# A change to a kernel

A Trainium2 kernel in raw Bass. Each change is traced through the code before it is run; then its result is given, and at the end why.

## The inputs

From the reference program:

~~~python
D_MODEL = 1024
BATCH = 1
SEQ = 256
DEPTH = 1
HEAD_DIM = 64
ROPE_THETA = 500000.0
LN_EPS = 1e-5
NSA_HEADS = 8
NSA_KV_HEADS = 2
CMP_LEN = 32
CMP_STRIDE = 16
CMP_HIDDEN = 128
SEL_BLOCK = 64
SEL_COUNT = 16
WINDOW = 512
NSA_Q_CHUNK = 64
FORCE_BONUS = 1e4
DSA_HEADS = 4
IDX_HEADS = 8
IDX_DIM = 32
DSA_TOPK_MAX = 256
DSA_Q_CHUNK = 128
MEM_HEADS = 4
MEM_LEN = 256
PEER_HEADS = 8
PEER_N_KEYS = 128
PEER_KEY_DIM = 256
PEER_TOPK = 16
PEER_CHUNK = 128
PEER_N_EXPERTS = PEER_N_KEYS * PEER_N_KEYS
DEEPNORM_ALPHA = (2.0 * DEPTH) ** 0.25
DEEPNORM_BETA = (8.0 * DEPTH) ** -0.25
IN_SPLITS = (
    NSA_HEADS * HEAD_DIM,
    6 * NSA_KV_HEADS * HEAD_DIM,
    3 * NSA_HEADS,
    DSA_HEADS * HEAD_DIM,
    2 * HEAD_DIM,
    IDX_HEADS * IDX_DIM,
    IDX_DIM,
    IDX_HEADS,
    MEM_HEADS * HEAD_DIM,
)
IN_WIDTH = sum(IN_SPLITS)
kernel_name = 'hybrid_nsa_dsa_mem_peer_deepnorm'
_drawn_inputs = setup_inputs
def setup_inputs(seed: int = 0) -> dict:
    key = jax.random.key(seed)
    ks = jax.random.split(key, 24)
    f32 = jnp.float32
    d = HEAD_DIM
    nrm = lambda k, shape, s: jax.random.normal(k, shape, f32) * s
    x = nrm(ks[0], (BATCH, SEQ, D_MODEL), 1.0)
    mem = nrm(ks[1], (BATCH, MEM_LEN, D_MODEL), 1.0)
    start = jax.random.randint(ks[2], (BATCH, 1), 0, 2048)
    positions = (start + jnp.arange(SEQ)[None, :]).astype(jnp.int32)
    half = PEER_KEY_DIM // 2
    return {
        'x': x,
        'mem': mem,
        'positions': positions,
        'w_in': nrm(ks[3], (DEPTH, D_MODEL, IN_WIDTH), D_MODEL ** -0.5),
        'nsa_pe_k': nrm(ks[4], (DEPTH, CMP_LEN, d), 0.1),
        'nsa_pe_v': nrm(ks[5], (DEPTH, CMP_LEN, d), 0.1),
        'nsa_cmp_w1_k': nrm(ks[6], (DEPTH, CMP_LEN * d, CMP_HIDDEN), (CMP_LEN * d) ** -0.5),
        'nsa_cmp_w2_k': nrm(ks[7], (DEPTH, CMP_HIDDEN, d), CMP_HIDDEN ** -0.5),
        'nsa_cmp_w1_v': nrm(ks[8], (DEPTH, CMP_LEN * d, CMP_HIDDEN), (CMP_LEN * d) ** -0.5),
        'nsa_cmp_w2_v': nrm(ks[9], (DEPTH, CMP_HIDDEN, d), CMP_HIDDEN ** -0.5),
        'w_mem_kv': nrm(ks[10], (DEPTH, D_MODEL, 2 * MEM_HEADS * d), D_MODEL ** -0.5),
        'w_out': nrm(ks[11], (DEPTH, D_MODEL, D_MODEL), D_MODEL ** -0.5 * DEEPNORM_BETA),
        'ln1_g': 1.0 + nrm(ks[12], (DEPTH, D_MODEL), 0.02),
        'ln1_b': nrm(ks[13], (DEPTH, D_MODEL), 0.02),
        'peer_w_query': nrm(ks[14], (DEPTH, D_MODEL, PEER_HEADS * PEER_KEY_DIM), D_MODEL ** -0.5),
        'peer_sub_keys_1': nrm(ks[15], (DEPTH, PEER_N_KEYS, half), half ** -0.5),
        'peer_sub_keys_2': nrm(ks[16], (DEPTH, PEER_N_KEYS, half), half ** -0.5),
        'peer_u': nrm(ks[17], (DEPTH, PEER_N_EXPERTS, D_MODEL), D_MODEL ** -0.5),
        'peer_v': nrm(ks[18], (DEPTH, PEER_N_EXPERTS, D_MODEL), DEEPNORM_BETA),
        'ln2_g': 1.0 + nrm(ks[19], (DEPTH, D_MODEL), 0.02),
        'ln2_b': nrm(ks[20], (DEPTH, D_MODEL), 0.02),
    }
def setup_inputs(seed=0):
    import zlib
    import numpy as np
    out = dict(_drawn_inputs(seed))
    spreads = {}
    factors = {'nsa_pe_k': 6.483, 'ln2_g': 2.842, 'ln2_b': 2.949}
    for name, (base, spread) in spreads.items():
        noise = np.random.default_rng([zlib.crc32(name.encode()), seed]).standard_normal(out[name].shape)
        drawn = base * np.exp(spread * noise) if base else spread * noise
        out[name] = jnp.asarray(drawn.astype(out[name].dtype))
    for name, factor in factors.items():
        out[name] = (out[name] * factor).astype(out[name].dtype)
    return out
~~~

## The kernel

This version passes the check below. Parts that the changes do not touch are left out, as marked.

~~~python
from contextlib import ExitStack
from itertools import chain
import numpy as np
import concourse.bass as bass
import concourse.mybir as mybir
F32 = mybir.dt.float32
F32R = mybir.dt.float32r
I32 = mybir.dt.int32
U32 = mybir.dt.uint32
ALU = mybir.AluOpType
ACT = mybir.ActivationFunctionType
AX_X = mybir.AxisListType.X
P = 128
D = 1024
S = 256
T = S // P
KD = D // P
HD = 64
SCALE = HD ** -0.5
# ... lines 20 to 25 left out
PH = 8
# ... lines 27 to 37 left out
POOL_HOT = 2
# ... lines 39 to 70 left out
K_ID, K_IOTA, K_TRI, K_CB, K_FREQ = 0, 128, 256, 512, 512 + T * NC
# ... lines 72 to 81 left out
    for at, half in ((0, 8), (8, 4)):
# ... lines 83 to 87 left out
A_X = A_TT + SLOTS * S
A_PT = A_X + 1024
A_CX = A_PT + 1024
# ... lines 91 to 98 left out
RING = 7
# ... lines 100 to 104 left out
A_END = A_EQ + PH * HK * (NLEAD + NCAND)
# ... lines 106 to 108 left out
UNITS = ([(0, kind, g, ALL4) for kind in ("sel", "win") for g in range(2)]
         + [(0, "dsa", 0, EVEN), (0, "dsa", 0, ODD)]
         + [(1, "sel", g, hs) for g in range(2) for hs in PAIRS] + [(1, "win", 0, hs) for hs in PAIRS]
         + [(0, "mem", 0, EVEN), (0, "mem", 0, ODD)]
         + [(1, "win", 1, hs) for hs in PAIRS]
         + [(1, "dsa", 0, EVEN), (1, "dsa", 0, ODD), (1, "mem", 0, EVEN), (1, "mem", 0, ODD)])
NU = len(UNITS)
FIRST1 = 6
MEM0 = 12
DSA1 = 16
TURNS = ([("u", u) for u in range(15)] + [("o", 0, 1), ("u", 15), ("u", 16), ("o", 0, 0)]
         + [("u", u) for u in range(17, NU)] + [("x", 0, 0), ("x", 0, 1)]
         + [("o", 1, 0), ("o", 1, 1), ("x", 1, 0), ("x", 1, 1)])
FIRST_HI = (22, 23, 26)
def peer_layer_kernel(nc, x, xT, memT, positions, w_tok, w_memq, w_memk, w_memv, w1k, w1v, w2k, w2v, peT,
                      w_out, ln1, wq, subk, uT, pv, ln2, consts, out):
    with ExitStack() as ctx:
        def sb(name, shape, dt=F32):
            return ctx.enter_context(nc.sbuf_tensor(name, shape, dt))
        def sem(name):
            return ctx.enter_context(nc.semaphore(name))
        arena = sb("arena", [P, A_ALL])
        slab_at = nc.sbuf_base
        slab = sb("slab", [P, 4 * 4096 + 128])
# ... lines 133 to 136 left out
        x1hl = nc.alloc_sbuf_tensor_at("x1hl", [P, KD, 2, S], F32R, offset=slab_at + 4 * 12416)
        xs = sb("xs", [P, T, D])
# ... lines 139 to 142 left out
        oh = slab[:, 4096:6144].rearrange("p (b a q n) -> p b a q n", b=2, a=2, q=4)
# ... lines 144 to 150 left out
        ps = ctx.enter_context(nc.psum_tensor("ps", [P, 8, 512], F32))
# ... lines 152 to 157 left out
        def small(n):
            at[0] += n
            assert at[0] <= 8320 - 6144 - K_ALL
            return sm[:, at[0] - n:at[0]]
        posf = small(T)
        ang = small(T * 12).rearrange("p (t f) -> p t f", t=T)
        turns = small(T * 12).rearrange("p (t f) -> p t f", t=T)
        cosv = small(T * 12).rearrange("p (t f) -> p t f", t=T)
        sinv = small(T * 12).rearrange("p (t f) -> p t f", t=T)
        gate = small(T * 24).rearrange("p (t h b) -> p t h b", t=T, b=3)
        iw = small(T * 8).rearrange("p (t h) -> p t h", t=T)
        kcbd = small(32)
        bnst1 = small(T * 12).rearrange("p (t a n) -> p t a n", t=T, a=2)
        mean1 = small(T * 2).rearrange("p (t n) -> p t n", t=T)
# ... lines 172 to 179 stand in the diff
        w2k_sb = gel[:, 1, 0:P]
        w2v_sb = gel[:, 1, P:P + HD]
        qT = gel[:, 0, :].rearrange("p (b t) -> p b t", b=2)
        subk_sb = small(2 * P).rearrange("p (a n) -> p a n", a=2)
# ... lines 184 to 187 left out
        ring = ar(A_RING, RING * 1024).rearrange("p (b n) -> p b n", b=RING)
# ... lines 189 to 204 left out
        TT = ar(A_TT, SLOTS * S).rearrange("p (s t) -> p s t", s=SLOTS)
        xb = [ar(A_X, 512), ar(A_X + 512, 512), ar(A_X2, 512)]
# ... lines 207 to 209 left out
        ocs = [oh[:, 1 - t, :, :, :].rearrange("p a b c -> p (a b c)") for t in range(T)]
        ghk = ar(A_CX, 32)
        ghv = ar(A_CX + 32, 256).rearrange("p (g j b) -> p g j b", g=2, j=4)
        vbd = ar(A_CX + 288, 512).rearrange("p (g j n) -> p g j n", g=2, j=4)
# ... lines 214 to 221 stand in the diff
        IX = ar(A_V + 512, 512).bitcast(U32).rearrange("p (t b k) -> p t b k", t=T, b=2 * PH)
        IF = ar(A_R, 256).rearrange("p (b k) -> p b k", b=2 * PH)
        cand = ar(A_R + 256, PH * NCAND).rearrange("p (h c) -> p h c", h=PH)
        cande = ar(A_R + 656, PH * NCAND).rearrange("p (h c) -> p h c", h=PH)
        tv = ar(A_R + 1056, 128).rearrange("p (h k) -> p h k", h=PH)
        ti = ar(A_R + 1184, 128).bitcast(U32).rearrange("p (h k) -> p h k", h=PH)
        tf = ar(A_R + 1312, 128).rearrange("p (h k) -> p h k", h=PH)
        gs = ar(A_R + 1440, 16)
        ex = ar(A_EX, 768).rearrange("p (t a s) -> p t a s", t=T, a=3)
        te = ar(A_EX + 768, 256).rearrange("p (t h k) -> p t h k", t=T, h=PH)
        eq = [ar(A_EQ, PH * HK * NLEAD), ar(A_EQ + PH * HK * NLEAD, PH * HK * NCAND)]
# ... lines 233 to 238 left out
        l_const, l_pos, l_pe, l_x = sem("l_const"), sem("l_pos"), sem("l_pe"), sem("l_x")
        l_mT, l_wmk, l_wmv, l_wmq = (sem(n) for n in ("l_mT", "l_wmk", "l_wmv", "l_wmq"))
        l_w = [sem(f"l_wtok{n}") for n in range(len(CHUNKS))]
        l_first = [sem(f"l_first{k}") for k in range(KD // 2)]
        l_w1, l_w2, l_wo, l_ln1 = sem("l_w1"), sem("l_w2"), sem("l_wo"), sem("l_ln1")
        l_ring = [sem(f"l_ring{b}") for b in range(RING)]
        l_sk, l_ln2 = sem("l_sk"), sem("l_ln2")
        pe_proj, h_saved = sem("pe_proj"), sem("h_saved")
        pe_memp, mem_saved = sem("pe_memp"), sem("mem_saved")
        dve_chain = sem("dve_chain")
        ang_ready, trig = sem("ang_ready"), sem("trig")
        roped = sem("roped")
        gate_exp = sem("gate_exp")
        pe_tr, tr_saved = sem("pe_tr"), sem("tr_saved")
        flat_ready, pe_hid, hid_act = sem("flat_ready"), sem("pe_hid"), sem("hid_act")
# ... lines 254 to 263 stand in the diff
        topped = sem("topped")
        g_shift, g_exp, route_ready = sem("g_shift"), sem("g_exp"), sem("route_ready")
        pe_rT, rT_saved = sem("pe_rT"), sem("rT_saved")
        n2_ready, oh2_ready = sem("n2_ready"), sem("oh2_ready")
        hot_dist, oh3_ready = sem("hot_dist"), sem("oh3_ready")
        oh_ready, pe_g = sem("oh_ready"), sem("pe_g")
        u_in = [sem(f"u_in{b}") for b in range(UR)]
        v_in = [sem(f"v_in{b}") for b in range(VR)]
        u_hi, u_lo, v_hi, v_lo = sem("u_hi"), sem("u_lo"), sem("v_hi"), sem("v_lo")
        pe_h, gelu_done, pre_gated, gated = sem("pe_h"), sem("gelu_done"), sem("pre_gated"), sem("gated")
        ones_low, ones_high, ones_mid, one_ready = (sem(n) for n in ("ones_low", "ones_high", "ones_mid", "one_ready"))
        a_hi, a_lo, pe_y = sem("a_hi"), sem("a_lo"), sem("pe_y")
        pe_tail, var2, root2 = sem("pe_tail"), sem("var2"), sem("root2")
# ... lines 277 to 282 stand in the diff
            return oh[:, g % 2]
        def gate_bank(g):
            return (2, 3, 6, 7)[g % GB]
# ... lines 286 to 297 left out
        def _(sp):
            for k in range(0, KD, 2):
                sp.dma_start(xT_sb[:, k:k + 2, :], xT[:, k:k + 2, :]).then_inc(l_first[k // 2], 16)
                sp.dma_start(w_t[:, k:k + 2, 0:512], w_tok[:, k:k + 2, 0:512]).then_inc(l_first[k // 2], 16)
            for n, (c0, w) in list(enumerate(CHUNKS))[1:]:
                sp.dma_start(w_t[:, :, c0:c0 + w], w_tok[:, :, c0:c0 + w]).then_inc(l_w[n], 16)
            sp.dma_start(w_mq, w_memq).then_inc(l_wmq, 16)
            sp.dma_start(memT_sb, memT).then_inc(l_mT, 16)
            sp.dma_start(w_mk, w_memk).then_inc(l_wmk, 16)
# ... lines 307 to 313 stand in the diff
                if j >= RING:
                    sp.wait_ge(pe_q, j - RING + 1)
                sp.dma_start(ring[:, j % RING, :], wq[j % (2 * PH)]).then_inc(l_ring[j % RING], 16)
            def load_u(c):
                if c >= UR:
                    sp.wait_ge(pe_h, c - UR + 1)
                sp.dma_start(u_raw(c), uT[c]).then_inc(u_in[c % UR], 16)
            for j in range(RING - 2):
                load_query(j)
# ... lines 323 to 329 stand in the diff
            for c in (0, 1, 4, 5):
                load_u(c)
            for j in range(22, 28):
                load_query(j)
            sp.wait_ge(topped, 1)
            for c in (2, 3):
                load_u(c)
            for j in range(28, 4 * PH):
                load_query(j)
            for c in range(UR, NK):
                load_u(c)
            for c in range(NK):
                if c == 0:
                    sp.wait_ge(pe_g, GN)
                elif 4 <= c < VR:
                    sp.wait_ge(pe_h, (NK - 1, NK, NK - 5, NK - 4)[c - 4])
                elif c >= VR:
                    sp.wait_ge(pe_y, c - VR + 1)
                sp.dma_start(raw[:, v_slot(c), :], pv[c]).then_inc(v_in[c % VR], 16)
            for t in range(T):
                for half in range(2):
                    cs = slice(half * 512, (half + 1) * 512)
                    sp.wait_ge(y_ready, 2 * t + half + 1)
                    sp.dma_start(out[t * P:(t + 1) * P, cs], xs[:, t, cs]).then_inc(stored, 16)
            sp.wait_ge(stored, 32 * T)
        @block.gpsimd
        def _(pool):
# ... lines 357 to 363 left out
            pool.wait_ge(q_saved, 4 * PH)
# ... lines 365 to 369 left out
            def onehots(g):
# ... lines 371 to 374 left out
                for q in range(POOL_HOT):
                    ins = nc.gpsimd.tensor_scalar(hot(g)[:, 0, q, :], iota, n2[:, g % 2, q:q + 1], None, ALU.is_equal)
                ins.then_inc(oh2_ready, 1)
# ... lines 378 to 388 left out
        def _(pe):
            def mm(o, lhsT, rhs, start, stop):
                return nc.tensor.matmul(o, lhsT, rhs, start=start, stop=stop, skip_group_check=True)
# ... lines 392 to 475 left out
            def compress_hidden():
                pe.wait_ge(l_w1, 32)
                for a in range(2):
                    pe.wait_ge(flat_ready, a + 1)
                    for l in range(LP):
                        last = mm(ps[:, 3, 32 * a:32 * a + 2 * NC], w1[:, a, l, :],
# ... lines 482 to 485 left out
            def compress_kv():
                pe.wait_ge(l_w2, 32)
                pe.wait_ge(hid_act, 3)
                mm(ps[:, 3, 64:64 + 2 * NC], w2k_sb, ghk[:, 0:2 * NC], True, True)
                for g in range(2):
                    last = mm(ps[:, 3, 128 + g * HD:128 + (g + 1) * HD],
                              ghv[:, g, :, :].rearrange("p j b -> p (j b)"), w2v_sb, False, True)
                last.then_inc(pe_kv, 1)
            def cmp_scores(t):
# ... lines 495 to 501 stand in the diff
            def cmp_turn(t):
                pe.wait_ge(cp_ready, t + 1)
                for g in range(2):
                    last = nc.tensor.transpose(ps[:, 3, 256 + g * P:256 + (g + 1) * P],
                                               pcp[:, 4 * g:4 * g + 4, :].rearrange("p h b -> p (h b)"), ident)
                last.then_inc(pe_cT, 1)
# ... lines 508 to 517 stand in the diff
                if u == 0:
                    pe.wait_ge(relu_done, 4)
                elif k == "mem":
                    pe.wait_ge(mem_saved, 4)
                elif u == FIRST1:
                    pe.wait_ge(tr_saved, 6)
                if u >= 2:
                    if UNITS[u - 2][1] == "mem":
                        pe.wait_ge(exp_done, u - 1)
                    else:
                        pe.wait_ge(neg_ready, u - 1)
                q0, q1 = t * P, (t + 1) * P
                for i, j in enumerate(heads):
                    if k in ("sel", "win"):
                        r = slice(64 * g, 64 * g + 64)
                        ops = (TT[r, NQ + j, q0:q1], TT[r, KS if k == "sel" else KW, 0:w])
                    elif k == "dsa":
                        r = slice(64 * (j % 2), 64 * (j % 2) + 64)
                        ops = (TT[r, DQ + j // 2, q0:q1], TT[r, KDD, 0:w])
                    else:
                        r = slice(64 * (j % 2), 64 * (j % 2) + 64)
                        ops = (mq[r, 0, j // 2, q0:q1], mq[r, 1, j // 2, :])
                    last = mm(ps[:, u % 2, i * w:(i + 1) * w], *ops, i == 0, True)
                last.then_inc(pe_s, 1)
# ... lines 542 to 548 stand in the diff
                last.then_inc(pe_pT, 1)
            def outputs(u):
                t, k, g, heads = UNITS[u]
                nb = width(t, k) // P
# ... lines 553 to 562 stand in the diff
                            v = h[:, b, C_VS + g * HD:C_VS + (g + 1) * HD]
                        elif k == "win":
                            v = h[:, b, C_VW + g * HD:C_VW + (g + 1) * HD]
                        elif k == "dsa":
                            v = h[:, b, C_VD:C_VD + HD]
                        else:
                            v = mq[:, 2, b, j * HD:(j + 1) * HD]
                        if k in ("sel", "win"):
                            o = ps[:, 6, (4 * g + j) * HD:(4 * g + j + 1) * HD]
# ... lines 572 to 585 stand in the diff
                                               ocs[t][:, (4 * part + i) * P:(4 * part + i + 1) * P], ident)
                last.then_inc(pe_pT, 1)
            def mix(t):
                parts = (1, 0) if t == 0 else (0, 1)
# ... lines 590 to 592 left out
                else:
                    pe.wait_ge(exp_done, NU)
                for part in parts:
                    pe.wait_ge(pT_saved, nth("o", t, part) + 1)
                    for half in range(2):
                        for k in range(4 * part, 4 * part + 4):
                            first, final = (part, k % 4) == (parts[0], 0), (part, k % 4) == (parts[1], 3)
                            last = mm(ps[:, 4 * (1 - t) + half, :], oT[t][:, k * P:(k + 1) * P],
                                      w_o[:, k, half * 512:(half + 1) * 512], first, final)
                            if final:
                                last.then_inc(pe_mix, 1)
                            yield
            def turn_x1(t):
                pe.wait_ge(x1_ready, t + 1)
                for part in range(2):
                    pe.wait_ge(pT_saved, nth("x", t, part))
                    for i in range(4):
                        last = nc.tensor.transpose(ps[:, 2, i * P:(i + 1) * P],
                                                   xs[:, t, (4 * part + i) * P:(4 * part + i + 1) * P], ident)
                    last.then_inc(pe_pT, 1)
            def subkey_scores(j):
                pe.wait_ge(q_saved, j + 1)
                if j >= 1:
                    pe.wait_ge(sk_saved, j)
                mm(ps[:, 3, 0:P], qT[:, j % 2, :], subk_sb[:, j % 2, :], True, True).then_inc(pe_sk, 1)
            def query(j):
# ... lines 619 to 625 stand in the diff
                if j >= 2:
                    pe.wait_ge(q_saved, j - 1)
                for k in range(KD):
                    last = mm(ps[:, 4 + j % 2, 0:P], ring[:, j % RING, k * P:(k + 1) * P], x1T[t][:, k, :],
                              k == 0, k == KD - 1)
                last.then_inc(pe_q, 1)
                if j >= 1:
                    subkey_scores(j - 1)
# ... lines 634 to 666 left out
            for u in range(FIRST1, NU):
# ... lines 668 to 698 left out
                if u == 12:
                    cmp_scores(0)
                if u == 16:
                    cmp_scores(1)
                if u == 17:
                    advance(mix0, 4)
            turn_x1(0)
            query(0)
            turn_out(1, 0)
            query(1)
            turn_out(1, 1)
            for _ in mix(1):
                pass
            for j in range(2, 2 * PH):
                query(j)
            turn_x1(1)
            for j in range(2 * PH, 4 * PH):
                query(j)
            subkey_scores(4 * PH - 1)
            def expert_in(c):
# ... lines 719 to 721 left out
                for k in range(KD):
                    ks = slice(k * P, (k + 1) * P)
                    ws = ((hi[:, c % UH, ks], 0), (hi[:, c % UH, ks], 1), (u_rest_of(c)[:, ks], 0))
                    for m, (w, part) in enumerate(ws):
                        last = mm(ps[:, c % 2, 0:S], w, x1hl[:, k, part, :], k == 0 and m == 0,
# ... lines 727 to 775 left out
        def _(act):
# ... lines 777 to 779 left out
            def save_projection(t, n):
# ... lines 781 to 783 left out
                nc.scalar.copy(h[:, t, c0:c0 + w], ps[:, 4 + i % 2, 0:w]).then_inc(h_saved, 1)
# ... lines 785 to 788 left out
            def save_memory(m):
                act.wait_ge(pe_memp, m + 1)
                nc.scalar.copy(mq[:, m // 2, m % 2, :], ps[:, 4 + m % 2, 0:S]).then_inc(mem_saved, 1)
            def save_tokens(t, q):
                act.wait_ge(pe_tr, t * 4 + q + 1)
                v = ps[:, q if t == 0 else 3, :].rearrange("p (s n) -> p s n", s=4)
                if q < 3:
                    nc.scalar.copy(TT[:, 4 * q:4 * q + 4, t * P:(t + 1) * P], v).then_inc(tr_saved, 1)
                else:
                    nc.scalar.copy(TT[0:64, 12:16, t * P:(t + 1) * P], v[0:64])
                    if t == 0:
                        nc.scalar.copy(TT[64:128, 12:16, 0:P - 1], v[64:128, :, 1:P]).then_inc(tr_saved, 1)
                    else:
                        nc.scalar.copy(TT[64:128, 12:16, P - 1:2 * P - 1], v[64:128]).then_inc(tr_saved, 1)
# ... lines 803 to 808 left out
            def compress_gelu():
# ... lines 810 to 812 left out
                for g in range(2):
                    nc.scalar.activation(ghv[:, g, :, 0:NC],
                                         ps[:, 3, 32 + g * NC:32 + (g + 1) * NC].unsqueeze(1).to_broadcast([P, 4, NC]),
                                         ACT.Gelu).then_inc(hid_act, 1)
            def cmp_exp(t):
                act.wait_ge(cx_ready, t + 1)
                nc.scalar.activation(pc, pc, ACT.Exp, scale=SCALE).then_inc(cx_exp, 1)
            def save_cmp(t):
                act.wait_ge(pe_cT, t + 1)
                nc.scalar.copy(pcT[:, t, :, :], ps[:, 3, 256:512].rearrange("p (g s) -> p g s", g=2)
                               ).then_inc(cT_saved, 1)
            def exps(u):
                t, k, g, heads = UNITS[u]
                w = width(t, k)
                act.wait_ge(neg_ready, u + 1)
                for i in range(len(heads)):
# ... lines 829 to 835 stand in the diff
                n = len(heads) * width(t, k)
                act.wait_ge(pe_pT, nth("u", u) + 1)
# ... lines 838 to 846 stand in the diff
            def root(t):
                act.wait_ge(var1, t + 1)
                nc.scalar.activation(lnst[:, t, 4:5], mean1[:, t, 1:2], ACT.Sqrt, bias=lnst[:, t, 7:8]).then_inc(root1, 1)
            def save_x1_turn(t):
                for part in range(2):
                    act.wait_ge(pe_pT, nth("x", t, part) + 1)
                    nc.scalar.copy(x1T[t][:, 4 * part:4 * part + 4, :],
                                   ps[:, 2, :].rearrange("p (k n) -> p k n", k=4)).then_inc(pT_saved, 1)
            def save_scores(j):
                act.wait_ge(pe_sk, j + 1)
                nc.scalar.copy(sc[j // (2 * PH)][:, j % (2 * PH), :], ps[:, 3, 0:P]).then_inc(sk_saved, 1)
            def save_query(j):
                act.wait_ge(pe_q, j + 1)
                if j >= 2:
                    act.wait_ge(pe_sk, j - 1)
                nc.scalar.copy(qT[:, j % 2, :], ps[:, 4 + j % 2, 0:P]).then_inc(q_saved, 1)
                if j >= 1:
                    save_scores(j - 1)
            def u_split(c):
# ... lines 866 to 868 left out
                nc.scalar.copy(hi[:, c % UH, :], u_raw(c)).then_inc(u_hi, 1)
# ... lines 870 to 879 left out
            for u in range(FIRST1):
# ... lines 881 to 884 left out
                    save_projection(1, 3)
                elif u == 3:
                    save_memory(0)
# ... lines 888 to 894 stand in the diff
                    save_tokens(1, 3)
                    exps(6)
                    exps(7)
            for u in range(FIRST1, NU):
# ... lines 899 to 905 left out
                if u + 2 < NU:
# ... lines 907 to 909 left out
                if u == 9:
                    compress_gelu()
                if u == 12:
# ... lines 913 to 919 stand in the diff
                    save_out_turn(0, 0)
                    cmp_exp(1)
                if u == 17:
                    save_cmp(1)
# ... lines 924 to 931 stand in the diff
            save_out_turn(1, 1)
            for j in range(2, 4 * PH):
                if j == 10:
                    root(1)
                if j == 2 * PH:
                    save_x1_turn(1)
                if j in FIRST_HI:
                    u_split(FIRST_HI.index(j))
                save_query(j)
            save_scores(4 * PH - 1)
            def gelu(c):
                act.wait_ge(pe_h, c + 1)
                if c < N0:
                    nc.scalar.activation(arena[:, c * S:(c + 1) * S], ps[:, c % 2, 0:S], ACT.Gelu).then_inc(gelu_done, 1)
                else:
                    if c >= N0 + 2:
                        act.wait_ge(gated, c - N0 - 1)
                    nc.scalar.activation(gel[:, c % 2, :], ps[:, c % 2, 0:S], ACT.Gelu).then_inc(gelu_done, 1)
# ... lines 950 to 958 left out
            def onehot(g):
                nc.scalar.activation(dist[:, g % 2, :], iota, ACT.Abs, scale=-1.0,
                                     bias=slotT[:, 1, 4 * g + POOL_HOT:4 * g + POOL_HOT + 1]).then_inc(hot_dist, 1)
# ... lines 962 to 966 left out
            def fill_ones(part):
# ... lines 968 to 971 left out
                nc.scalar.copy(arena[:, at:at + n], one.to_broadcast([P, n])).then_inc(ones_mid, 1)
            def v_split(c):
# ... lines 974 to 978 left out
                nc.scalar.copy(hi[:, v_hi_slot(c), :], raw[:, v_slot(c), :]).then_inc(v_hi, 1)
# ... lines 980 to 1000 left out
            for t in range(T):
                act.wait_ge(var2, t + 1)
                nc.scalar.activation(lnst[:, t, 4:5], mean2[:, t, 1:2], ACT.Sqrt, bias=lnst[:, t, 7:8]).then_inc(root2, 1)
        @block.vector
        def _(dve):
            v = nc.vector
            count = [0]
            def did(ins):
                count[0] += 1
                ins.then_inc(dve_chain, 1)
            def settle():
                dve.wait_ge(dve_chain, count[0])
# ... lines 1013 to 1036 left out
            v.tensor_scalar(turns, turns, 0.0, None, ALU.add).then_inc(ang_ready, 1)
# ... lines 1038 to 1044 left out
            def rope(t):
                dve.wait_ge(h_saved, DONE[t])
                jobs = []
                for c0, heads, hd, f0, r0 in ((0, N64, HD, 0, 0), (C_IQ, N32, IDX_D, 8, 608)):
                    half = hd // 8
                    hv = h[:, t, c0:c0 + heads * hd].rearrange("p (h d) -> p h d", h=heads)
                    x1, x2 = hv[:, :, 0:half], hv[:, :, half:2 * half]
                    cs = cosv[:, t, f0:f0 + half].unsqueeze(1).to_broadcast([P, heads, half])
# ... lines 1053 to 1083 left out
            def index_sum(t):
                w = width(t, "idx")
                tri = kc[:, K_TRI + S - w:K_TRI + S]
                for n, i in enumerate((0, 4, 1, 5, 2, 6, 3, 7)):
# ... lines 1088 to 1090 left out
                    v.scalar_tensor_tensor(out=score[:, t, 0:w], in0=rl[t][:, i % 4, i // 4, :],
                                           scalar=iw[:, t, i:i + 1], in1=tri if n == 0 else score[:, t, 0:w],
                                           op0=ALU.mult, op1=ALU.add).then_inc(idx_read, 1)
# ... lines 1094 to 1106 left out
            def compress_input():
                dve.wait_ge(l_pe, 16)
                dve.wait_ge(tr_saved, 8)
                for a in range(2):
                    s0 = KC if a == 0 else VC
                    for g in range(2):
                        src = bass.AP(TT.tensor, TT[:, s0 + g, :].offset, [list(TT.ap[0]), [2, LP], [CMP_STRIDE, NC]])
                        ins = v.tensor_tensor(flat[:, a, :, g, :], src,
                                              pe_sb[:, a, :].unsqueeze(2).to_broadcast([P, LP, NC]), ALU.add)
                    ins.then_inc(flat_ready, 1)
            def compress_save():
# ... lines 1118 to 1120 left out
                for g in range(2):
                    for j in range(4):
                        r = slice(32 * j, 32 * j + 32)
                        ins = v.tensor_copy(vbd[r, g, j, :], ps[r, 3, 128 + g * HD:128 + (g + 1) * HD])
                ins.then_inc(kv_saved, 1)
# ... lines 1126 to 1138 left out
            def cmp_probs(t):
# ... lines 1140 to 1144 left out
                did(v.reciprocal(cmax, cmax))
                settle()
                did(v.tensor_tensor(cmax, cmax, gate[:, t, :, 0], ALU.mult))
                settle()
                if t:
                    dve.wait_ge(pe_cT, t)
                v.tensor_tensor(pcp[:, :, 0:NC], pc, cmax.unsqueeze(2).to_broadcast([P, 8, NC]), ALU.mult
                                ).then_inc(cp_ready, 1)
            def maxima(u):
                t, k, g, heads = UNITS[u]
                w = width(t, k)
                dve.wait_ge(pe_s, u + 1)
                if u >= 3:
                    dve.wait_ge(pe_pT, nth("u", u - 3) + 1)
                c = slice(4 * (u % 2), 4 * (u % 2) + len(heads))
                if k == "mem":
                    did(v.tensor_reduce(gmax[:, c], ps[:, u % 2, :].rearrange("p (h s) -> p h s", h=2), AX_X, ALU.max))
                else:
                    bias = dbias[:, t, 0:w] if k == "dsa" else kc[:, K_TRI + S - w:K_TRI + S]
                    for i in range(len(heads)):
                        did(v.tensor_tensor_reduce(out=xb[u % 3][:, i * w:(i + 1) * w], in0=ps[:, u % 2, i * w:(i + 1) * w],
                                                   in1=bias, scale=1.0, scalar=TAKEN, op0=ALU.add, op1=ALU.max,
# ... lines 1167 to 1186 stand in the diff
                    dve.wait_ge(pe_mix, 2 * t + half + 1)
                    did(v.scalar_tensor_tensor(out=xs[:, t, cs], in0=xs[:, t, cs], scalar=ALPHA,
                                               in1=ps[:, 4 * (1 - t) + half, :], op0=ALU.mult, op1=ALU.add))
                    settle()
                    did(v.bn_stats(bnst1[:, t, half, :], xs[:, t, cs]))
                settle()
                v.bn_aggr(mean1[:, t, :], bnst1[:, t, :, :]).then_inc(var1, 1)
            def norm_centre(t):
                dve.wait_ge(var1, t + 1)
                for half in range(2):
                    cs = slice(half * 512, (half + 1) * 512)
                    did(v.scalar_tensor_tensor(out=xs[:, t, cs], in0=xs[:, t, cs], scalar=mean1[:, t, 0:1],
                                               in1=ln_sb[:, 0, cs], op0=ALU.subtract, op1=ALU.mult))
            def norm_scale(t):
# ... lines 1201 to 1203 left out
                for half in range(2):
                    cs = slice(half * 512, (half + 1) * 512)
                    ins = v.scalar_tensor_tensor(out=xs[:, t, cs], in0=xs[:, t, cs], scalar=lnst[:, t, 5:6],
                                                 in1=ln_sb[:, 1, cs], op0=ALU.mult, op1=ALU.add)
                ins.then_inc(x1_ready, 1)
# ... lines 1209 to 1239 left out
            def subkey_tops(t, b, fills):
                dve.wait_ge(sk_saved, 2 * PH * t + b + 2)
# ... lines 1242 to 1244 left out
            index_sum(0)
            maxima(0)
            maxima(1)
# ... lines 1248 to 1254 stand in the diff
                    for _ in range(3):
# ... lines 1256 to 1268 stand in the diff
                    maxima(u + 2)
                if u == 6:
                    compress_input()
                if u == 7:
                    index_sum(1)
# ... lines 1274 to 1298 stand in the diff
            split_x1(0)
            for b in range(0, 10, 2):
                subkey_tops(0, b, 0)
            def route(t):
# ... lines 1303 to 1308 left out
                did(v.tensor_scalar(i1, i1, float(NK), None, ALU.mult))
# ... lines 1310 to 1321 left out
                v.tensor_tensor(te[:, t], tv, tv[:, :, 0:1].to_broadcast([P, PH, TK]), ALU.subtract).then_inc(g_shift, 1)
# ... lines 1323 to 1357 left out
            v.tensor_scalar(lnst[:, 0, 6:7], lnst[:, 0, 7:8], 0.0, None, ALU.add).then_inc(topped, 1)
# ... lines 1359 to 1371 left out
            def onehots(g):
                if g >= 2:
                    dve.wait_ge(pe_g, g - 1)
                for q in range(4):
# ... lines 1376 to 1378 left out
                    ins = v.tensor_scalar(hot(g)[:, 1, q, :], iota, slotT[:, 0, tok], slotT[:, 2, tok],
                                          ALU.is_equal, ALU.mult)
                ins.then_inc(oh_ready, 1)
# ... lines 1382 to 1393 left out
            def block_gate(c, groups):
# ... lines 1395 to 1400 left out
                v.tensor_tensor(a, gel[:, c % 2, :], a, ALU.mult).then_inc(gated, 1)
# ... lines 1402 to 1443 left out
            for t in range(T):
                for half in range(2):
                    cs = slice(half * 512, (half + 1) * 512)
                    dve.wait_ge(pe_tail, 1 if t == 0 else 2 + half)
# ... lines 1448 to 1454 left out
                for half in range(2):
                    cs = slice(half * 512, (half + 1) * 512)
# ... lines 1457 to 1462 left out
                    v.scalar_tensor_tensor(out=xs[:, t, cs], in0=xs[:, t, cs], scalar=lnst[:, t, 5:6],
                                           in1=ln2_sb[:, 1, cs], op0=ALU.mult, op1=ALU.add).then_inc(y_ready, 1)
# ... lines 1465 to 1504 left out
~~~

## The check

Each version is built for the chip and then run in the instruction-level simulator with its race detector on. The run must end, and the outputs must be finite and agree with the reference within bounds. A version can fail by a data race, a semaphore race, a deadlock, NaN or inf, wrong values, a read of memory that it has not written, or a refusal by the build. The simulator fills memory that was never written with NaN and refuses most reads of bytes that still belong to an earlier tile.

## Change 1, to the kernel above

~~~diff
--- before.py
+++ after.py
@@ -172,8 +172,8 @@
         cmax = small(8)
         gmax = small(16)
         gneg = small(16)
-        gden = small(16)
-        grec = small(16)
+        gden = small(T * 24).rearrange("p (t n) -> p t n", t=T)
+        grec = small(T * 24).rearrange("p (t n) -> p t n", t=T)
         gcoef = small(16)
         slotT = small(3 * S).rearrange("p (a t) -> p a t", a=3)
         pe_sb = small(2 * LP).rearrange("p (a l) -> p a l", a=2)
@@ -214,8 +214,8 @@
         pc = ar(A_CX + 800, 120).rearrange("p (h b) -> p h b", h=8)
         pcp = ar(A_CX + 920, 256).rearrange("p (h b) -> p h b", h=8)
         pcT = ar(A_CX + 1176, 512).rearrange("p (t g s) -> p t g s", t=T, g=2)
-        score = oh[:, 0, 0, :, :].rearrange("p a b -> p (a b)").rearrange("p (t s) -> p t s", t=T)
-        dbias = oh[:, 0, 1, :, :].rearrange("p a b -> p (a b)").rearrange("p (t s) -> p t s", t=T)
+        score = xs[:, 1, 0:512].rearrange("p (t s) -> p t s", t=T)
+        dbias = xs[:, 1, 512:1024].rearrange("p (t s) -> p t s", t=T)
         top8 = gcoef[:, 0:8]
         x1T = [ar(A_XT0, 1024).rearrange("p (k t) -> p k t", k=KD), ar(A_XT1, 1024).rearrange("p (k t) -> p k t", k=KD)]
         V = ar(A_V, 512).rearrange("p (t b k) -> p t b k", t=T, b=2 * PH)
@@ -254,10 +254,10 @@
         pad_zero, pe_kv, kv_saved = sem("pad_zero"), sem("pe_kv"), sem("kv_saved")
         pe_idx, relu_done, idx_read = sem("pe_idx"), sem("relu_done"), sem("idx_read")
         pe_cs, cx_ready, cx_exp, cp_ready = sem("pe_cs"), sem("cx_ready"), sem("cx_exp"), sem("cp_ready")
-        pe_cT, cT_saved, pe_co = sem("pe_cT"), sem("cT_saved"), sem("pe_co")
-        pe_s, neg_ready, exp_done, prob_ready = sem("pe_s"), sem("neg_ready"), sem("exp_done"), sem("prob_ready")
+        pe_cT, cT_saved, pe_co, cmp_added = sem("pe_cT"), sem("cT_saved"), sem("pe_co"), sem("cmp_added")
+        pe_s, neg_ready, exp_done = sem("pe_s"), sem("neg_ready"), sem("exp_done")
         pe_pT, pT_saved, pe_pv = sem("pe_pT"), sem("pT_saved"), sem("pe_pv")
-        o_saved, o_final, pe_mix = sem("o_saved"), sem("o_final"), sem("pe_mix")
+        nsa_scaled, pair_scaled, pe_mix = sem("nsa_scaled"), sem("pair_scaled"), sem("pe_mix")
         var1, root1 = sem("var1"), sem("root1")
         x1_ready, x1_split = sem("x1_ready"), sem("x1_split")
         pe_q, q_saved, pe_sk, sk_saved = sem("pe_q"), sem("q_saved"), sem("pe_sk"), sem("sk_saved")
@@ -277,6 +277,12 @@
         y_ready, stored = sem("y_ready"), sem("stored")
         def width(t, k):
             return MEM if k == "mem" else P * (t + 1)
+        def sums(u):
+            t, k, g, heads = UNITS[u]
+            c = {"sel": 4 * g, "win": 8 + 4 * g, "dsa": 16, "mem": 20}[k]
+            return [gden[:, t, c + j:c + j + 1] for j in heads]
+        def last_of(t, k):
+            return max(u for u in range(NU) if UNITS[u][0] == t and UNITS[u][1] == k)
         def nth(*event):
             return TURNS.index(event)
         def hot(g):
@@ -307,7 +313,7 @@
             sp.dma_start(w_mv, w_memv).then_inc(l_wmv, 16)
             sp.dma_start(w1[:, 0], w1k).then_inc(l_w1, 16)
             sp.dma_start(w1[:, 1], w1v).then_inc(l_w1, 16)
-            sp.dma_start(xs[:, :, :], x).then_inc(l_x, 16)
+            sp.dma_start(xs[:, 0, :], x[:, 0, :]).then_inc(l_x, 16)
             sp.wait_ge(pe_proj, T * len(CHUNKS))
             sp.dma_start(w_o, w_out).then_inc(l_wo, 16)
             def load_query(j):
@@ -323,7 +329,11 @@
             sp.wait_ge(pe_hid, 2)
             sp.dma_start(ln_sb, ln1.partition_broadcast(P)).then_inc(l_ln1, 16)
             sp.wait_ge(idx_read, 16)
-            for j in range(RING - 2, 22):
+            for j in range(RING - 2, RING):
+                load_query(j)
+            sp.wait_ge(neg_ready, last_of(1, "dsa") + 1)
+            sp.dma_start(xs[:, 1, :], x[:, 1, :]).then_inc(l_x, 16)
+            for j in range(RING, 22):
                 load_query(j)
             sp.wait_ge(pe_mix, 2 * T)
             sp.wait_ge(x1_ready, 2)
@@ -495,7 +505,7 @@
                 if t == 0:
                     pe.wait_ge(kv_saved, 1)
                 else:
-                    pe.wait_ge(o_final, 1)
+                    pe.wait_ge(cmp_added, 1)
                 for j in range(4):
                     last = mm(ps[:, 3, j * 32:(j + 1) * 32], TT[:, NQ + j, t * P:(t + 1) * P], kcbd, j == 0, True)
                 last.then_inc(pe_cs, 1)
@@ -508,10 +518,9 @@
             def cmp_out(t):
                 pe.wait_ge(cT_saved, t + 1)
                 for g in range(2):
-                    last = mm(ps[:, 3 if t == 0 else 6, g * S:(g + 1) * S], pcT[:, t, g, :],
-                              vbd[:, g, :, :].rearrange("p j n -> p (j n)"), t == 0 and g == 0, True)
-                if t == 0:
-                    last.then_inc(pe_co, 1)
+                    last = mm(ps[:, 3, g * S:(g + 1) * S], pcT[:, t, g, :],
+                              vbd[:, g, :, :].rearrange("p j n -> p (j n)"), g == 0, True)
+                last.then_inc(pe_co, 1)
             def scores(u):
                 t, k, g, heads = UNITS[u]
                 w = width(t, k)
@@ -542,7 +551,7 @@
             def turn(u):
                 t, k, g, heads = UNITS[u]
                 n = len(heads) * width(t, k) // P
-                pe.wait_ge(prob_ready, u + 1)
+                pe.wait_ge(exp_done, u + 1)
                 pe.wait_ge(pT_saved, nth("u", u))
                 for b in range(n):
                     last = nc.tensor.transpose(ps[:, 2, b * P:(b + 1) * P], xb[u % 3][:, b * P:(b + 1) * P], ident)
@@ -553,10 +562,10 @@
                 pe.wait_ge(pT_saved, nth("u", u) + 1)
                 if u == MEM0:
                     pe.wait_ge(mem_saved, 6)
-                if u == FIRST1:
-                    pe.wait_ge(o_saved, 1)
+                if k in ("sel", "win") and g == 0 and heads[0] == 0 and u:
+                    pe.wait_ge(nsa_scaled, 2 * t + (k == "win"))
                 if u == DSA1:
-                    pe.wait_ge(o_saved, 2)
+                    pe.wait_ge(pair_scaled, 1)
                 for i, j in enumerate(heads):
                     for b in range(nb):
                         if k == "sel":
@@ -572,14 +581,15 @@
                         else:
                             c0 = (0 if k == "dsa" else S) + j * HD
                             o = ps[:, 7, c0:c0 + HD]
-                        first = (k == "sel" and g == 0 or k == "dsa") and j == 0 and b == 0
+                        first = (k in ("sel", "win") and g == 0 or k == "dsa") and j == 0 and b == 0
                         n = i * nb + b
                         last = mm(o, PT[:, u % 2, n * P:(n + 1) * P], v, first, True)
                 last.then_inc(pe_pv, 1)
             def turn_out(t, part):
-                if t == 0 and part == 0:
-                    pe.wait_ge(o_final, 1)
-                pe.wait_ge(o_saved, 2 * t + 1 + part)
+                if part == 0:
+                    pe.wait_ge(cmp_added, t + 1)
+                else:
+                    pe.wait_ge(pair_scaled, t + 1)
                 pe.wait_ge(pT_saved, nth("o", t, part))
                 for i in range(4):
                     last = nc.tensor.transpose(ps[:, 2, i * P:(i + 1) * P],
@@ -619,7 +629,7 @@
                 t = j // (2 * PH)
                 if j == 0:
                     pe.wait_ge(l_sk, 16)
-                    pe.wait_ge(cT_saved, T)
+                    pe.wait_ge(cmp_added, T)
                 if j % (2 * PH) == 0:
                     pe.wait_ge(pT_saved, nth("x", t, 1) + 1)
                 pe.wait_ge(l_ring[j % RING], (j // RING + 1) * 16)
@@ -829,7 +839,7 @@
                     c = 4 * (u % 2) + i
                     o = xb[u % 3][:, i * w:(i + 1) * w]
                     ins = nc.scalar.activation(o, ps[:, u % 2, i * w:(i + 1) * w] if k == "mem" else o, ACT.Exp,
-                                               bias=gneg[:, c:c + 1], scale=SCALE, accum_out=gden[:, c:c + 1])
+                                               bias=gneg[:, c:c + 1], scale=SCALE, accum_out=sums(u)[i])
                 ins.then_inc(exp_done, 1)
             def save_turn(u):
                 t, k, g, heads = UNITS[u]
@@ -838,9 +848,6 @@
                 if u >= 2:
                     act.wait_ge(pe_pv, u - 1)
                 nc.scalar.copy(PT[:, u % 2, 0:n], ps[:, 2, 0:n]).then_inc(pT_saved, 1)
-            def save_o(t, half):
-                act.wait_ge(pe_pv, (4, MEM0 + 2)[half] if t == 0 else NU)
-                nc.scalar.copy(ocs[t][:, half * 512:(half + 1) * 512], ps[:, 6 + half, :]).then_inc(o_saved, 1)
             def save_out_turn(t, part):
                 act.wait_ge(pe_pT, nth("o", t, part) + 1)
                 nc.scalar.copy(oT[t][:, part * 512:(part + 1) * 512], ps[:, 2, :]).then_inc(pT_saved, 1)
@@ -888,7 +895,6 @@
                 elif u == 4:
                     save_tokens(1, 0)
                     save_tokens(1, 1)
-                    save_o(0, 0)
                 elif u == 5:
                     save_tokens(1, 2)
                     save_memory(1)
@@ -913,7 +919,6 @@
                     cmp_exp(0)
                 if u == 13:
                     save_cmp(0)
-                    save_o(0, 1)
                 if u == 14:
                     save_out_turn(0, 1)
                 if u == 16:
@@ -924,8 +929,6 @@
                 if u == 19:
                     root(0)
             save_x1_turn(0)
-            save_o(1, 0)
-            save_o(1, 1)
             save_query(0)
             save_out_turn(1, 0)
             save_query(1)
@@ -1167,20 +1170,37 @@
                                                    accum_out=gmax[:, 4 * (u % 2) + i:4 * (u % 2) + i + 1]))
                 settle()
                 v.tensor_scalar(gneg[:, c], gmax[:, c], -SCALE, None, ALU.mult).then_inc(neg_ready, 1)
-            def normalise(u):
-                t, k, g, heads = UNITS[u]
-                w = width(t, k)
-                n = len(heads)
-                c = slice(4 * (u % 2), 4 * (u % 2) + n)
-                dve.wait_ge(exp_done, u + 1)
-                did(v.reciprocal(grec[:, c], gden[:, c]))
-                settle()
-                if k in ("sel", "win"):
-                    did(v.tensor_tensor(grec[:, c], grec[:, c],
-                                        gate[:, t, 4 * g + heads[0]:4 * g + heads[0] + n, 1 if k == "sel" else 2], ALU.mult))
+            def weights(t, k):
+                dve.wait_ge(exp_done, last_of(t, k) + 1)
+                c = {"sel": slice(0, 8), "win": slice(8, 16), "mem": slice(16, 24)}[k]
+                did(v.reciprocal(grec[:, t, c], gden[:, t, c]))
+                settle()
+                if k != "mem":
+                    did(v.tensor_tensor(grec[:, t, c], grec[:, t, c], gate[:, t, :, 1 if k == "sel" else 2], ALU.mult))
                     settle()
-                p = xb[u % 3][:, 0:n * w].rearrange("p (h s) -> p h s", h=n)
-                v.tensor_tensor(p, p, grec[:, c].unsqueeze(2).to_broadcast([P, n, w]), ALU.mult).then_inc(prob_ready, 1)
+            def scale_selected(t):
+                dve.wait_ge(pe_pv, last_of(t, "sel") + 1)
+                v.tensor_tensor(ocs[t][:, 0:512].rearrange("p (h d) -> p h d", h=8),
+                                ps[:, 6, :].rearrange("p (h d) -> p h d", h=8),
+                                grec[:, t, 0:8].unsqueeze(2).to_broadcast([P, 8, HD]), ALU.mult).then_inc(nsa_scaled, 1)
+            def add_window(t):
+                dve.wait_ge(pe_pv, last_of(t, "win") + 1)
+                dve.wait_ge(nsa_scaled, 2 * t + 1)
+                for hh in range(8):
+                    cs = slice(hh * HD, (hh + 1) * HD)
+                    ins = v.scalar_tensor_tensor(out=ocs[t][:, cs], in0=ps[:, 6, cs], scalar=grec[:, t, 8 + hh:9 + hh],
+                                                 in1=ocs[t][:, cs], op0=ALU.mult, op1=ALU.add)
+                ins.then_inc(nsa_scaled, 1)
+            def add_compressed(t):
+                dve.wait_ge(nsa_scaled, 2 * t + 2)
+                dve.wait_ge(pe_co, t + 1)
+                v.tensor_tensor(ocs[t][:, 0:512], ps[:, 3, :], ocs[t][:, 0:512], ALU.add).then_inc(cmp_added, 1)
+                dve.wait_ge(cmp_added, t + 1)
+            def scale_pair(t):
+                dve.wait_ge(pe_pv, last_of(t, "mem") + 1)
+                v.tensor_tensor(ocs[t][:, 512:1024].rearrange("p (h d) -> p h d", h=8),
+                                ps[:, 7, :].rearrange("p (h d) -> p h d", h=8),
+                                grec[:, t, 16:24].unsqueeze(2).to_broadcast([P, 8, HD]), ALU.mult).then_inc(pair_scaled, 1)
             def norm_sum(t):
                 for half in range(2):
                     cs = slice(half * 512, (half + 1) * 512)
@@ -1248,7 +1268,6 @@
             index_round(0)
             index_round(0)
             for u in range(FIRST1):
-                normalise(u)
                 if u + 2 < FIRST1:
                     maxima(u + 2)
                 if u < 2:
@@ -1256,13 +1275,17 @@
                         index_round(0)
                 if u == 1:
                     index_bias(0)
+                    weights(0, "sel")
+                    scale_selected(0)
                 if u == 2:
                     rope(1)
+                if u == 3:
+                    weights(0, "win")
+                    add_window(0)
                 if u == 5:
                     maxima(6)
                     maxima(7)
             for u in range(FIRST1, NU):
-                normalise(u)
                 if u == 13:
                     index_bias(1)
                 if u + 2 < NU:
@@ -1274,25 +1297,36 @@
                 if 8 <= u <= 11:
                     index_round(1)
                     index_round(1)
+                if u == 9:
+                    weights(1, "sel")
+                    scale_selected(1)
                 if u == 11:
                     compress_save()
                 if u == 12:
                     cmp_shift(0)
                     cmp_probs(0)
+                if u == 13:
+                    weights(0, "mem")
+                    scale_pair(0)
                 if u == 14:
-                    dve.wait_ge(o_saved, 1)
-                    dve.wait_ge(pe_co, 1)
-                    v.tensor_tensor(ocs[0][:, 0:512], ps[:, 3, :], ocs[0][:, 0:512], ALU.add).then_inc(o_final, 1)
+                    add_compressed(0)
+                if u == 15:
+                    weights(1, "win")
+                    add_window(1)
                 if u == 16:
                     cmp_shift(1)
                     cmp_probs(1)
                 if u == 18:
+                    add_compressed(1)
                     dve.wait_ge(l_x, 16)
                     dve.wait_ge(l_ln1, 16)
                     norm_sum(0)
                     norm_centre(0)
                 if u == 19:
+                    weights(1, "mem")
+                    scale_pair(1)
                     norm_scale(0)
+            dve.wait_ge(l_x, 32)
             norm_sum(1)
             norm_centre(1)
             norm_scale(1)
~~~

### Trace

1. Hunks in order.
- `gden`, `grec` grow from 16 to 48 columns each and are indexed by t.
- `score`, `dbias` move from `oh[:, 0]` to `xs[:, 1]`.
- `prob_ready`, `o_saved`, `o_final` go; `cmp_added`, `nsa_scaled`, `pair_scaled` come.
- `sums`, `last_of` are added.
- The load of x splits in two, both on `l_x`; the second waits for `neg_ready`.
- `cmp_scores(1)` waits for `cmp_added`; `cmp_out(1)` moves from bank 6 to bank 3.
- `turn` waits for `exp_done`.
- `outputs` gets new waits and a start flag for win; `turn_out` and `query` get new waits.
- ACT: `accum_out` goes to `sums(u)[i]`; `save_o` is removed.
- DVE: `normalise` is replaced by `weights`, `scale_selected`, `add_window`, `add_compressed`, `scale_pair`.

2. Unit numbers from `UNITS`: 0,1 sel t0; 2,3 win t0; 4,5 dsa t0; 6-9 sel t1; 10,11 win g0 t1; 12,13 mem t0; 14,15 win g1 t1; 16,17 dsa t1; 18,19 mem t1. `last_of` gives sel 1 and 9, win 3 and 15, mem 13 and 19, dsa of t1 17.

3. Space and columns. `small` grows by 64 columns (256 bytes). `K_ALL` and lines 184-187 are left out, so the total cannot be formed. `sums` gives sel 0-7, win 8-15, dsa 16-19, mem 20-23, all disjoint. `weights(t, "mem")` reads 16:24 after `exp_done` 14 or 20, which also covers dsa. Each column is written before it is read.

4. Bank 6. Does anything overwrite a sum before it is read? `outputs(2)` waits `nsa_scaled` 1, `outputs(6)` waits 2, `outputs(10)` waits 3. DVE produces these in the order `scale_selected(0)` (`pe_pv` 2), `add_window(0)` (`pe_pv` 4), `scale_selected(1)` (`pe_pv` 10), `add_window(1)` (`pe_pv` 16). Start flags at units 0, 2, 6 and 10 clear the bank's bits, so each group begins by overwriting. This assumes the first pair begins with head 0; `PAIRS` is left out.

5. Bank 7. dsa head 0 starts the bank, and the mem columns find cleared bits and overwrite. `outputs(16)` waits `pair_scaled` 1, given after `pe_pv` 14. The new DVE reads take one PSUM input each, in fp32, which is legal. `grec` is settled before it is used as a scalar, as the Trainium skill's Vector engine page requires for a read after a write on the same engine.

6. Bank 3. `cmp_scores(1)` waits `cmp_added` 1, so the read in `add_compressed(0)` is over. `cmp_out(1)` follows `cT_saved` 2. `query(0)` waits `cmp_added` 2, ahead of `subkey_scores(0)`. Nothing is left open.

7. Do the new DVE waits close a cycle? At DVE u=1, `pe_pv` 2 needs `outputs(1)`; maxima 2 and 3 are already issued. At u=9, `pe_pv` 10 needs at most `exp_done` 11, from maxima 10, issued at u=8. At u=15, maxima 16 and 17 are issued. At u=19, `outputs(19)` must lie before `turn_x1(0)`, for the printed text after the loop has none. No cycle shows; PE lines 634-666 and 668-698 are left out.

8. `xs[:, 1]`. `score` is last needed by `index_bias(1)` at u=13 and `dbias` by `maxima(17)`. `neg_ready` 18 comes after the settle in `maxima(17)`, so the load cannot overwrite a live bias. `ocs[1]`, which is `oh[:, 0]`, no longer holds the score when written at u=9.

9. `l_x`. The first load covers `xs[:, 0, :]`, the second `xs[:, 1, :]`. DVE at u=18 does `dve.wait_ge(l_x, 16)`. Does anything prove that load 1 has ended before load 2 is issued? SP waits only on `pe_proj`, `pe_hid`, `idx_read`, `neg_ready` and similar, none downstream of load 1. The skill's DMA page says completion is not FIFO per issuing engine and that two DMAs in flight on one semaphore can meet a wait early. So, if nothing else shows DVE that load 1 has ended, 16 can be reached by load 2's increments: a possible semaphore race, late in the run.

10. The removed `normalise(u)`. It carried `dve.wait_ge(exp_done, u + 1)` and stood just before `maxima(u + 2)`. What else relied on it? `maxima` writes `gneg[:, c]` with c starting at `4 * (u % 2)`, while `exps(u)` on ACT reads `bias=gneg[:, c:c + 1]` from the same slot. `gneg` still has 16 columns and two live slots, so unit u+2 reuses unit u's columns.

11. By hand, unit 0 against unit 2. `maxima(0)` writes `gneg[0:4]` and gives `neg_ready` 1; ACT `exps(0)` reads columns 0..3 over four activations and then gives `exp_done` 1. DVE at u=0 now goes straight to `maxima(2)`. Its waits are `pe_s` 3 and, because of `if u >= 3`, no `pe_pT` wait. It then writes `gneg[0:4]`. `scores(2)` on PE waits only `neg_ready` 1, which precedes `exps(0)` instead of following it.

12. A middle trip: `maxima(10)` against `exps(8)`, slot 0. The waits are `pe_s` 11 and `pe_pT` for turn 7. Turn 7 needed `exp_done` 8, which ends `exps(7)`, not `exps(8)`. `scores(10)` waits `neg_ready` 9. The last such pair, `maxima(19)` with `exps(17)`, has the same form: turn 16 gives `exp_done` 17, one short of 18.

13. Could PE order save it? It would if `scores(u+2)` is issued after `turn(u)`, which waits `exp_done` u+1. That order is in left-out lines. The printed waits speak against it: `scores` has its own `exp_done` u-1 wait for mem and `neg_ready` u-1 otherwise, and `maxima` waits on `pe_pT` of u-3. All three would be needless if turn u-2 preceded scores u. `settle()` covers only `dve_chain`, so it says nothing about ACT.

14. The other buffers that `normalise` guarded: `xb[u % 3]` is protected by the `pe_pT` wait on u-3. Score banks 0 and 1 are protected for sel, win and dsa by `neg_ready`, since their exp reads `xb`, and for mem by `exp_done`. `gden` has no reuse. Only `gneg` loses its guard.

15. Weighing. The exposed place met first is `gneg[0:4]`: written by `maxima(2)` on DVE and read by `exps(0)` on ACT, with no printed wait between them. The `l_x` wait at 16 is a possible second fault, met near unit 18. The forecast is a data race on `gneg`; the remaining doubt is the unprinted PE issue order.

Verdict before the run: it fails with a data race (chance of passing: 20 in 100).

### Result

The version failed with a data race.

~~~text
RaceCondition: Single-core race (core 0)
WRITE(slab) without proper synchronization with prior op READ(slab) which is Activation instruction #19, but this WRITE is only synchronized with Activation instructions through #18.
Prior Instruction I-7738 : ACT Activation wait:S[neg_ready]>=1 out=[dt.float32@arena_set+20480:[[32768, 128], [1, 128]], dt.float32@slab_set+6960:[[16512, 128], [1, 1]]] in=[dt.float32@arena_set+20480:[[32768, 128], [1, 128]], dt.float32@slab_set+6944:[[16512, 128], [1, 1]], 0.125, 0] func=ActivationFunctionType.Exp 
Current Instruction I-9582 : DVE TensorScalarPtr wait:S[dve_chain]>=54 out=[dt.float32@slab_set+6944:[[16512, 128], [1, 4]]] in=[dt.float32@slab_set+6928:[[16512, 128], [1, 4]], -0.125] op0=AluOpType.mult reverse0=False op1=AluOpType.bypass reverse1=False apply_transpose=False is_tensor_scalar_addr=False is_scalar_tensor_tensor=False is_tensor_tensor_scan=False negate_second_output=False  update:S[neg_ready]++1
~~~

## Trying a fix

Steps 10 and 11 found this: DVE I-9582 in `maxima(2)` writes `gneg` at slab column 6944 while I-7738 in `exps(0)`, Activation #19, reads it; DVE is covered through #18. `maxima` must wait for unit u-2's `exp_done`. Step 9's `l_x` overlap is also given an order at its source.

~~~diff
--- before.py
+++ after.py
@@ -333,4 +333,5 @@
                 load_query(j)
             sp.wait_ge(neg_ready, last_of(1, "dsa") + 1)
+            sp.wait_ge(l_x, 16)
             sp.dma_start(xs[:, 1, :], x[:, 1, :]).then_inc(l_x, 16)
             for j in range(RING, 22):
@@ -1158,4 +1159,6 @@
                 w = width(t, k)
                 dve.wait_ge(pe_s, u + 1)
+                if u >= 2:
+                    dve.wait_ge(exp_done, u - 1)
                 if u >= 3:
                     dve.wait_ge(pe_pT, nth("u", u - 3) + 1)
~~~

Each `gneg` slot is rewritten only after the exponentials that read it. `maxima(u + 2)` regains the count `normalise(u)` waited for, so no new cycle is expected. The second x load starts after the first has counted 16, so the later wait for 16 is sound. No space or semaphore is added. The main risk is a second race in left-out lines, such as the earlier writes of `ocs[0]` over a buffer sharing its bytes. Chance of passing: 80 in 100.

The patched version passed the check.

The run confirms that the patched version passes as a whole; it was not run on a chip. The `exp_done` wait cures the `gneg` fault, and change 1 is kept whole. It gives up the overlap of `maxima(u + 2)` with `exps(u)`; placed just before the `gneg` write, it would leave the reductions free. The need for the `l_x` wait is not proven by the run. The named `ocs[0]` risk rested on left-out lines.

## Why change 1 failed

The race message sets the rule: a write on one engine has to be ordered after the last read of the same bytes on another. Before change 1, `dve.wait_ge(exp_done, u + 1)` in `normalise(u)` gave that order ahead of `maxima(u + 2)`. The skill's architecture overview calls unsynchronised access by two engines a real hazard.

For `l_x`, an increment that a wait does not count is safe if ordered after the wait or after the increments that it counts. In the failing version SP gave the second load of x neither order, which matters only if nothing else had shown DVE that the first load had landed.

The order on `gneg` is missing on a chip too. A wholly swapped bias would largely cancel between the exponentials and their sum, so visible damage needs a change mid-instruction, overflow or underflow; not run.

The trace in hindsight. The forecast was right. Steps 10 and 11 decided it, naming `gneg[0:4]`, `maxima(2)` and `exps(0)`, the very pair reported.

Step 13 rested on left-out PE order. The failing run settles it for the first pair: nothing places the end of `exps(0)` before `maxima(2)`. The later pairs of step 12 were not reported separately, and they rest on left-out lines: `cmp_probs(1)`, for one, stands ahead of `maxima(19)` on DVE, and its wait for `cmp_exp(1)` on ACT, if it has one, is not printed. Steps 4 and 7 leaned on the unprinted `PAIRS` and on unprinted PE lines. The pass shows that the patched version ends with right values, which agrees with both; it does not print those lines.

The possible second fault, of step 9, was never reported; the failing run stopped on `gneg`, and the patched version already waits for `l_x` 16 before it issues the second load. The printed waits do not show the order, and whether DVE lacked it rests on left-out lines.

To carry over. When a block holding a cross-engine wait is removed, list every buffer that later instructions on that queue rewrite or read, rotating slots and small statistics columns included, and count whether the remaining waits reach the last access on another engine that each must follow.
